# A change to a kernel

A Trainium2 kernel in raw Bass. Each change is traced through the code before it is run; then its result is given, and at the end why.

## The inputs

From the reference program:

~~~python
D_MODEL = 1024
BATCH = 1
SEQ = 1024
DEPTH = 2
N_A = DEPTH // 2
N_B = DEPTH - N_A
D_RNN = D_MODEL
LRU_BLOCK_W = 256
LRU_BLOCKS = D_RNN // LRU_BLOCK_W
CONV_W = 4
LRU_C = 8.0
N_HEADS = 16
HEAD_DIM = D_MODEL // N_HEADS
Q_BLOCK = 128
D_FF = ((8 * D_MODEL + 3 * 256 - 1) // (3 * 256)) * 256
EPS = 1e-6
kernel_name = "hawk_fox_yoco_hybrid"
_drawn_inputs = setup_inputs
def setup_inputs(seed: int = 0) -> dict:
    key = jax.random.key(seed)
    ks = jax.random.split(key, 20)
    f32 = jnp.float32
    nrm = lambda k, shape, fan_in: jax.random.normal(k, shape, f32) * (fan_in ** -0.5)
    gain = lambda k, shape: 1.0 + 0.01 * jax.random.normal(k, shape, f32)
    x = jax.random.normal(ks[0], (BATCH, SEQ, D_MODEL), f32)
    norm_mix = gain(ks[1], (DEPTH, D_MODEL))
    norm_ffn = gain(ks[2], (DEPTH, D_MODEL))
    w_ffn_in = nrm(ks[3], (DEPTH, D_MODEL, 2 * D_FF), D_MODEL)
    w_ffn_out = nrm(ks[4], (DEPTH, D_FF, D_MODEL), D_FF)
    w_rec_in = nrm(ks[5], (N_A, D_MODEL, 2 * D_RNN), D_MODEL)
    conv_w = nrm(ks[6], (N_A, CONV_W, D_RNN), CONV_W)
    conv_b = 0.01 * jax.random.normal(ks[7], (N_A, D_RNN), f32)
    w_lru_gates = nrm(ks[8], (N_A, LRU_BLOCKS, LRU_BLOCK_W, 2 * LRU_BLOCK_W), LRU_BLOCK_W)
    b_lru_gates = 0.01 * jax.random.normal(ks[9], (N_A, LRU_BLOCKS, 2 * LRU_BLOCK_W), f32)
    u = jax.random.uniform(ks[10], (N_A, D_RNN), f32, 0.9, 0.999)
    s = u ** (1.0 / LRU_C)
    lru_param = jnp.log(s) - jnp.log1p(-s)
    w_rec_out = nrm(ks[11], (N_A, D_RNN, D_MODEL), D_RNN)
    norm_kv = gain(ks[12], (D_MODEL,))
    w_kvf = nrm(ks[13], (D_MODEL, 2 * D_MODEL + N_HEADS), D_MODEL)
    b_forget = jnp.linspace(1.0, 5.0, N_HEADS, dtype=f32) + 0.1 * jax.random.normal(ks[14], (N_HEADS,), f32)
    w_q = nrm(ks[15], (N_B, D_MODEL, D_MODEL), D_MODEL)
    w_o = nrm(ks[16], (N_B, D_MODEL, D_MODEL), D_MODEL)
    norm_final = gain(ks[17], (D_MODEL,))
    return {"x": x, "norm_mix": norm_mix, "norm_ffn": norm_ffn, "w_ffn_in": w_ffn_in,
            "w_ffn_out": w_ffn_out, "w_rec_in": w_rec_in, "conv_w": conv_w, "conv_b": conv_b,
            "w_lru_gates": w_lru_gates, "b_lru_gates": b_lru_gates, "lru_param": lru_param,
            "w_rec_out": w_rec_out, "norm_kv": norm_kv, "w_kvf": w_kvf, "b_forget": b_forget,
            "w_q": w_q, "w_o": w_o, "norm_final": norm_final}
def setup_inputs(seed=0):
    import zlib
    import numpy as np
    out = dict(_drawn_inputs(seed))
    spreads = {}
    factors = {'norm_mix': 8.0,
     'norm_ffn': 17.058,
     'b_lru_gates': 8.0,
     'norm_kv': 101.22,
     'norm_final': 189.783,
     'conv_b': 3.266}
    for name, (base, spread) in spreads.items():
        noise = np.random.default_rng([zlib.crc32(name.encode()), seed]).standard_normal(out[name].shape)
        drawn = base * np.exp(spread * noise) if base else spread * noise
        out[name] = __import__('jax').numpy.asarray(drawn.astype(out[name].dtype))
    for name, factor in factors.items():
        out[name] = (out[name] * factor).astype(out[name].dtype)
    return out
~~~

## The kernel

This version passes the check below. Parts that the changes do not touch are left out, as marked.

~~~python
import concourse.bass as bass
from concourse import mybir
from contextlib import ExitStack
F32 = mybir.dt.float32
F32R = mybir.dt.float32r
BF16 = mybir.dt.bfloat16
ALU = mybir.AluOpType
ACT = mybir.ActivationFunctionType
AX = mybir.AxisListType
P = 128
BANK = 512
EPS = 1e-6
# ... lines 13 to 25 left out
    def use(self, name, j, i=0):
        base, order, first, stride = self.segments[name]
        s = order[j]
        per = order.count(s) // stride
        return s, i * per + (base[s] - first * per + order[:j].count(s) + 1)
RANGE_ORDER = [3, 0, 2, 1]
UNIT_STEPS = [
    "T0 T1 X Y p p p p T2 V0 V1 T3 S0 S1 p V2 p V3",
    "O T0 S0 S1 p V0 p",
    "O T0 T1 S0 p V0 T2 S1 p V1 p V2 p",
    "O T0 T1 S0 S1 p V0 p V1 p p",
    "O T0 T1 p p V0 T2 p V1 T3 S0 p V2 S1 p V3",
    "O T0 S0 S1 p V0 p p",
    "O T0 T1 S0 p V0 T2 S1 p V1 p V2 p",
    "O T0 T1 R p p V0 p V1 p",
]
LAST_UNIT_STEPS = [
    "T0 T1 X Y p p p T2 V0 V1 T3 S0 S1 p V2 p V3",
    "O T0 S0 S1 p V0 p",
    "O T0 T1 S0 p V0 T2 S1 p V1 p V2 p",
    "O T0 T1 S0 S1 p V0 p V1 p p",
    "O T0 T1 p p V0 T2 p V1 T3 S0 p V2 S1 V3",
    "O T0 S0 S1 p V0 p p",
    "O T0 T1 S0 p V0 T2 S1 p V1 V2 p",
# ... lines 50 to 55 stand in the diff
LOW_O_AT = {(-1, "S1"): (0, 1), (-1, "B"): (2,), (0, "T2"): (3,), (0, "S1"): (4,), (1, "V0"): (5,),
# ... lines 57 to 64 stand in the diff
    return steps
def hawk_fox_yoco(nc, x, norm_mix, norm_ffn, w_ffn_in, w_ffn_out, w_rec_in, conv_w, conv_b,
                  w_lru_gates, b_lru_gates, lru_param, w_rec_out, norm_kv, w_kvf, b_forget,
                  w_q, w_o, norm_final, out):
    S, D = x.shape[1], x.shape[2]
# ... lines 70 to 74 left out
    HEADS = w_kvf.shape[1] - 2 * D
    HD = D // HEADS
    PAIRS = HEADS * HD // P
# ... lines 78 to 80 left out
    assert KT == 8 and S == 2 * BANK and LW == 2 * P and HD == 64 and FF % (2 * P) == 0
# ... lines 82 to 85 left out
    pieces = Turns(6)
# ... lines 87 to 96 left out
    tiles = Turns(4)
# ... lines 98 to 113 left out
    LRU_STEPS, FORGET_STEPS, INVERSE_USED = 16, 10, 6
# ... lines 115 to 124 left out
    with ExitStack() as life:
        def sb(name, shape, dt, at=life):
            return at.enter_context(nc.sbuf_tensor(name, shape, dt))
        def sem(name):
            return life.enter_context(nc.semaphore(name))
# ... lines 130 to 157 left out
        with ExitStack() as att:
            kh = sb("kh", [P, 2, S], F32R, att)
            kl = sb("kl", [P, 2, S], F32R, att)
# ... lines 161 to 163 left out
            probs = [sb(f"probs{b}", [P, 2, S // (b + 1)], F32, att) for b in range(2)]
# ... lines 165 to 198 left out
        ps = [life.enter_context(nc.psum_tensor(f"ps{s}", [P, S], F32)) for s in range(4)]
        t_ps = [ps[2][:, b * BANK:(b + 1) * BANK] for b in range(2)]
        o_ps = ps[3][:, 0:2 * P]
        f_ps = ps[3][:, BANK:2 * BANK]
# ... lines 203 to 210 left out
        drained = [sem(f"drained{s}") for s in range(4)]
# ... lines 212 to 218 left out
        kq_filled = sem("kq_filled")
        v_filled = sem("v_filled")
        f_drained = sem("f_drained")
# ... lines 222 to 241 left out
        h_ready = sem("h_ready")
        hh_ready = sem("hh_ready")
        hl_ready = sem("hl_ready")
        forget_filled = sem("forget_filled")
# ... lines 246 to 251 stand in the diff
        o_filled = sem("o_filled")
        kh_ready = sem("kh_ready")
        kl_ready = sem("kl_ready")
        kdup_ready = sem("kdup_ready")
        q2_ready = sem("q2_ready")
        w_gained = sem("w_gained")
# ... lines 258 to 351 left out
        GAINED = {"F": lambda i: 1, "K": lambda i: i * 3 + 2, "Q": lambda i: i * 3 + 3, "V": lambda i: i * 3 + 4}
        def mean_of(seg):
            return rstd[:, :], ps[3][:, :]
        def o_part(n):
            return slice(2 * (n % 4), min(2 * (n % 4) + 2, PAIRS - 1)), slice(n // 4 * BANK, (n // 4 + 1) * BANK)
# ... lines 357 to 360 left out
        def s_tile(i, u, half):
            return tiles.use("att", half if u == 0 else 2 * u + half + 1, i)
# ... lines 363 to 366 left out
        def f_before(i):
            return i * 6 + 4
        def kq_count(i, j, half):
            return i * 4 + (2 * j + half + 1)
        def tiles_before(u):
            return sum(range_of(v) + 1 for v in range(u))
        def pt_used_at(i, t):
            u = max(v for v in range(UNITS) if tiles_before(v) <= t)
# ... lines 375 to 380 stand in the diff
        @block.sync
        def _(sp):
            def load(use, src, k=KT, wait=True):
                slot, n = use
# ... lines 385 to 436 left out
            sp.wait_ge(forget_dve, 1)
            sp.dma_start(raw[slot][:, :].rearrange("p (k n) -> p k n", k=KT)[:, :, 0:HEADS],
                         w_kvf[:, 2 * D:].rearrange("(k p) n -> p k n", p=P)).then_inc(loaded[slot], 16)
            for j, (kind, i) in enumerate((("K", 0), ("Q", 0), ("V", 0), ("K", 1), ("Q", 1))):
                if kind == "V":
                    for k in range(KT):
                        slot, n = tiles.use("ffn0E", k)
                        sp.wait_ge(drained[slot], n)
# ... lines 445 to 470 left out
        def _(pool):
# ... lines 472 to 482 left out
            pool.affine_select(out=negsel[:, :], in_=negsel[:, :], compare_op=ALU.not_equal, fill=-1.0, base=0,
                               pattern=[[-1, HEADS]], channel_multiplier=1).then_inc(const_zero, 1)
# ... lines 485 to 490 left out
            def gain_piece(use, gain, n=P):
# ... lines 492 to 495 left out
                pool.tensor_tensor(w, w, g, ALU.mult).then_inc(w_gained, 1)
# ... lines 497 to 508 left out
            def pool_pair(i, uses, next_k=None, with_p=True):
# ... lines 510 to 514 left out
                if with_p:
                    pool.wait_ge(o_added, i * UNITS + 4)
                    gain_piece(uses["nextV"], GAIN["V"])
# ... lines 518 to 520 left out
                    pool.wait_ge(w_gained, GAINED["V"](i + 1) + (next_k is not None))
# ... lines 522 to 531 left out
                    pool.tensor_tensor(sq(seg, 0), sq(seg, 0), sq(seg, k), ALU.add).then_inc(sq_summed, 1)
            sum_squares("start")
            run_squares("recE")
            gain_piece(pieces.use("forget", 0), V_KV, HEADS)
            gain_piece(pieces.use("attA", 0), GAIN["K"])
# ... lines 537 to 542 stand in the diff
            gain_piece(att_uses(0)["K"], GAIN["K"])
            pool.wait_ge(w_gained, GAINED["K"](1))
            pool_pair(0, att_uses(0), att_uses(None, 0, 0)["K"])
            with pool.Fori(0, (PAIRS - 2) // 2 - 1) as it:
# ... lines 547 to 552 left out
            pool_pair(PAIRS - 1, att_uses(PAIRS - 1, None, 1), with_p=False)
# ... lines 554 to 556 left out
        def _(pe):
            halves = [slice(0, BANK), slice(BANK, S)]
            def claim(use):
                slot, n = use
                pe.wait_ge(drained[slot], n - 1)
                return ps[slot]
# ... lines 563 to 601 left out
            def run_stat(seg):
                claim(tiles.use(seg, 8))
                pe.wait_ge(sq_summed, SUMMED[seg] + RUN_SUMS)
                for h in halves:
                    last = pe.matmul(ps[3][:, h], ones[:, :], sq(seg, 0)[:, h], start=True, stop=True)
                last.then_inc(stat_filled, 1)
            def first_part(seg, piece, tile, k, filled=in_filled):
# ... lines 609 to 615 left out
                last = term_product(ps[tile[0]], (*stationary(slot, m, 0, P), hi[:, m, :], lo[:, m, :]),
                                    k == 0, k == KT - 1)
                if k == KT - 1:
                    last.then_inc(filled, 1)
            def out_and_stat(seg, tile_of, firsts):
                for m in range(KT):
                    tile_of(m)
# ... lines 623 to 629 stand in the diff
                    slot, n = pieces.use(piece_seg, m // 4)
                    tile = tiles.use(seg, m)
                    if k == 0:
                        claim(tile)
                    pe.wait_ge(lo_ready[slot], n)
                    last = term_product(ps[tile[0]], (*stationary(slot, k, m % 4, BANK), hi[:, k, :], lo[:, k, :]),
# ... lines 636 to 662 left out
            pe.transpose(ps[3][:, 0:V_ALL], vrow[:, :], ident[0:V_ALL, 0:V_ALL]).then_inc(vec_filled, 1)
# ... lines 664 to 762 left out
            def turn_block(b):
                if b == 0:
                    for m in range(4, 8):
                        slot, n = tiles.use("ffn1Z", 1 + m, GROUPS - 1)
                        pe.wait_ge(drained[slot], n)
# ... lines 768 to 795 left out
            def projection_part(acc, piece, half, k, filled=kq_filled):
                slot, n = piece
                if k == 0:
                    pe.wait_ge(lo_ready[slot], n)
                w_hi, w_lo = stationary(slot, k, 0, P)
                h = halves[half]
                for p, (w, v) in enumerate(((w_hi, xh), (w_hi, xl), (w_lo, xh))):
                    last = pe.matmul(acc, w, v[:, k, h], start=(k == 0 and p == 0), stop=(k == KT - 1 and p == 2))
                if k == KT - 1:
                    last.then_inc(filled, 1)
# ... lines 806 to 821 left out
            def transposes(i, u, m):
                t = tiles_before(u) + m
                if m == 0:
                    for half in range(2):
                        slot, n = s_tile(i, u, half)
                        pe.wait_ge(drained[slot], n)
                if t >= 2 or not (isinstance(i, int) and i == 0):
                    pe.wait_ge(ptl_ready, i * T_PAIR + (t - 1))
                for kb, q0, col in blocks_of(range_of(u), m):
                    for q in range(q0, 2):
                        last = pe.transpose(t_ps[t % 2][:, col + (q - q0) * P:col + (q - q0 + 1) * P],
                                            probs[u % 2][:, q, kb * P:(kb + 1) * P], ident[:, :])
# ... lines 834 to 846 left out
            def head_ready(i, j):
                pe.wait_ge(kdup_ready, i * 2 + (j + 1))
                pe.wait_ge(kl_ready, i * 2 + (j + 1))
                pe.wait_ge(q2_ready, i * 2 + (j + 1))
                pe.wait_ge(ql_ready, i * 2 + (j + 1))
                pe.wait_ge(sel_ready, i * 2 + (j + 1))
# ... lines 853 to 870 stand in the diff
                        for b in range(QB):
                            last = pe.transpose(acc[:, b * P:(b + 1) * P], kv_tmp[:, b * P:(b + 1) * P], ident[:, :])
                        last.then_inc(vt_filled, 1)
                    elif step == "R":
# ... lines 875 to 882 stand in the diff
                    elif step[0] == "T":
                        if (u, m) == (0, 0):
                            pe.wait_ge(f_drained, f_before(i) + 1)
                        transposes(i, u, m)
                    elif step[0] == "V":
                        if (u, m) == (0, 0):
                            pe.wait_ge(drained[vt_tile(i)[0]], vt_tile(i)[1])
                        values(i, u, m)
                    elif step == "p" and not with_p:
                        m, half = EARLY_PARTS[p // (PAIRS - 1)]
                        k = p % (PAIRS - 1)
                        slot, n = pieces.use("attE", m)
                        if k == 0:
                            pe.wait_ge(f_drained, f_read)
                            f += 1
                            f_read = f_before(i) + f
                            pe.wait_ge(lo_ready[slot], n)
                        pe.wait_ge(ol_ready, 4 * half + k // 2 + 1)
                        w_hi, w_lo = stationary(slot, k, 0, P)
                        for q, (w, v) in enumerate(((w_hi, xh), (w_hi, xl), (w_lo, xh))):
                            last = pe.matmul(f_ps, w, v[:, k, halves[half]], start=(k == 0 and q == 0),
# ... lines 904 to 907 left out
                    elif step == "p":
                        if p % KT == 0:
                            pe.wait_ge(f_drained, f_read)
                            f += 1
                            f_read = f_before(i) + f
                        projection_part(f_ps, uses["K" if p < 2 * KT else "Q"], p // KT % 2, p % KT)
                        p += 1
            def wo_part(acc, piece, k0, k1, start=0):
                slot, n = piece
                pe.wait_ge(lo_ready[slot], n)
                for k in range(k0, k1):
                    pe.wait_ge(ol_ready, O_SPLITS if k < PAIRS - 1 else O_SPLITS + 1)
                    w_hi, w_lo = stationary(slot, k, 0, P)
                    for p, (w, v) in enumerate(((w_hi, xh), (w_hi, xl), (w_lo, xh))):
                        for h in halves:
# ... lines 923 to 925 left out
            def wo_tile(m):
# ... lines 927 to 929 left out
                if m == 2:
                    pe.wait_ge(f_drained, f_before(PAIRS - 1) + 2 + len(EARLY_PARTS))
                    wo_part(ps[tile[0]], piece, PAIRS - 1, PAIRS).then_inc(out_filled, 1)
                elif m < 2:
# ... lines 934 to 948 stand in the diff
                    pair(it * 2 + (d + 1), att_uses(None, it, d))
            pair(PAIRS - 1, att_uses(PAIRS - 1, None, 1), with_p=False)
            out_and_stat("attE", wo_tile, ffn_firsts(1))
            ffn(1)
        @block.scalar
        def _(act):
            def split_hi(use, free, gain=None, k0=0, k1=KT, scaled=None):
                slot, n = use
                if k0 == 0:
                    if scaled is None:
                        act.wait_ge(loaded[slot], n * 16)
                    else:
                        act.wait_ge(w_gained, scaled)
                    if free is not None:
                        act.wait_ge(*free)
                if gain is None:
                    act.activation(wh[slot][:, :], raw[slot][:, :], ACT.Copy).then_inc(hi_ready[slot], 1)
                    return
                for k in range(k0, k1):
                    last = act.activation(wh[slot][:, k * P:(k + 1) * P], raw[slot][:, k * P:(k + 1) * P],
                                          ACT.Copy, scale=vec[:, gain + k:gain + k + 1])
                if k1 == KT:
                    last.then_inc(hi_ready[slot], 1)
            def halves_of_resid(seg, k):
                slot, t = tiles.use(seg, k)
                act.wait_ge(drained[slot], t)
                m = feature(seg, k)
                xh = x_halves(seg)[0]
                if seg in X_GAIN:
                    g = X_GAIN[seg] + m
                    act.activation(xh[:, m, :], resid[:, m, :], ACT.Copy,
                                   scale=vec[:, g:g + 1]).then_inc(xh_ready, 1)
                else:
                    act.activation(xh[:, m, :], resid[:, m, :], ACT.Copy).then_inc(xh_ready, 1)
# ... lines 983 to 987 left out
            def root(seg):
                slot, n = tiles.use(seg, 8)
                act.wait_ge(drained[slot], n)
# ... lines 991 to 999 left out
            act.wait_ge(drained[3], 1)
# ... lines 1001 to 1006 left out
            act.activation(lru[:, 1, :], lru[:, 0, :], ACT.Exp).then_inc(lru_step, 1)
            act.wait_ge(lru_step, 3)
            act.activation(lru[:, 3, :], lru[:, 2, :], ACT.Ln).then_inc(lru_step, 1)
            split_hi(pieces.use("recA", 3), (in_filled, 1))
            root("start")
            def conv_high(b, t):
                act.wait_ge(conv_ready, b * 2 + (t + 1))
                act.activation(ch[:, t, :], tmp[1 + 2 * t][:, :], ACT.Copy).then_inc(ch_ready, 1)
            def gate_gelu(seg, b, t):
                slot, n = tiles.use(seg, gate_tile(seg, t), b)
                act.wait_ge(drained[slot], n)
                act.activation(gelu[:, t, :], gelu[:, t, :], ACT.Gelu_apprx_tanh).then_inc(gelu_ready, 1)
            def lru_gates(seg, first, b, t, at=None, between=None):
# ... lines 1020 to 1028 left out
                act.activation(at[0][:, :], ps[r_slot][:, :], ACT.Sigmoid,
                               bias=vec[:, bass.ds(b * 4 + (bias + 2 + t), 1)]).then_inc(drained[r_slot], 1)
                act.wait_ge(gates_filled, b * 4 + (2 * t + 2))
                act.activation(at[2][:, :], ps[i_slot][:, :], ACT.Sigmoid,
                               bias=vec[:, bass.ds(b * 4 + (bias + t), 1)]).then_inc(drained[i_slot], 1)
                act.wait_ge(drained[r_slot], tiles.use(seg, first + 2 * t, b)[1])
                act.activation(at[1][:, :], at[0][:, :], ACT.Tanh,
                               scale=lru[:, 0, bass.ds(b * 2 + t, 1)]).then_inc(lru_act, 1)
                act.wait_ge(lru_act, b * 6 + (3 * t + 1))
                act.activation(at[0][:, :], at[0][:, :], ACT.Exp,
                               scale=lru[:, 1, bass.ds(b * 2 + t, 1)]).then_inc(lru_act, 1)
# ... lines 1040 to 1042 left out
            def y_high(b, t):
                act.wait_ge(y_ready, b * 2 + (t + 1))
                act.activation(yh[:, t, :], gelu[:, t, :], ACT.Copy).then_inc(yh_ready, 1)
# ... lines 1046 to 1084 left out
            def last_y_high(t):
                act.wait_ge(y_ready, (BLOCKS - 1) * 2 + (t + 1))
                act.activation(ch[:, t, :], gelu[:, t, :], ACT.Copy).then_inc(yh_ready, 1)
# ... lines 1088 to 1101 left out
            def ffn(f):
                seg0, seg = f"ffn{f}A", f"ffn{f}L"
                def silu(sg, tile, grp, t):
                    slot, n = tiles.use(sg, tile, grp)
                    act.wait_ge(drained[slot], n)
                    act.activation(ffn_tmp[f][t][:, :], ffn_tmp[f][t][:, :], ACT.Silu).then_inc(silu_ready, 1)
                def h_high(grp, t):
                    act.wait_ge(h_ready, grp * 2 + (2 * f * GROUPS + t + 1))
                    act.activation(hidden_h[f][:, t, :], ffn_tmp[f][2 + t][:, :], ACT.Copy).then_inc(hh_ready, 1)
                def keep_rows(blocks):
                    for b in blocks:
                        slot, _ = turn_tile(b)
                        act.wait_ge(turned, b + 1)
                        act.activation(token_rows(b), by_block(ps[slot][:, :]), ACT.Copy).then_inc(drained[slot], 1)
# ... lines 1116 to 1122 left out
                def body(grp, last):
# ... lines 1124 to 1134 left out
                    if last:
                        split_hi(pieces.use(f"ffn{f}E", 0), FFN_END[f][0])
                    else:
                        split_hi(pieces.use(seg, 0, grp + 1), ffn_free(f, 0, grp + 1))
# ... lines 1139 to 1141 left out
                    if last:
                        split_hi(pieces.use(f"ffn{f}E", 1), FFN_END[f][1])
                    else:
                        split_hi(pieces.use(seg, 1, grp + 1), ffn_free(f, 1, grp + 1))
# ... lines 1146 to 1149 left out
            epilogue("recE", [lambda: split_hi(pieces.use("ffn0A", 0), FFN_START[0][0]),
                              lambda: split_hi(pieces.use("ffn0A", 1), FFN_START[0][1])],
                     lambda: split_hi(pieces.use("ffn0A", 2), FFN_START[0][2]))
            ffn(0)
            epilogue("ffn0E", [lambda: split_hi(pieces.use("forget", 0), (gates_filled, 4 * BLOCKS),
# ... lines 1155 to 1168 stand in the diff
                for j in range(2):
                    mine = slice(j * HD, (j + 1) * HD)
                    last = act.activation(kh[mine, j, :], kv_tmp[mine, :], ACT.Copy)
                last.then_inc(kh_ready, 1)
                act.wait_ge(kh_ready, i + 1)
# ... lines 1174 to 1189 stand in the diff
                act.wait_ge(v_filled, 2 * PAIRS - 1 + n // 4)
                act.activation(xh[:, ks, h], resid[:, ks, h], ACT.Copy).then_inc(oh_ready, 1)
            def exponentials(i, u, half):
                n, w = 2 * u + half, (2 * range_of(u) + half + 1) * P
                slot, _ = s_tile(i, u, half)
                col = u // RANGES * QB + 2 * range_of(u) + half
                act.wait_ge(nmax_ready, i * 2 * QB + (n + 1))
                if u == 0 and not (isinstance(i, int) and i == 0):
# ... lines 1198 to 1200 left out
                act.activation(probs[u % 2][:, half, 0:w], ps[slot][:, 0:w], ACT.Exp,
                               bias=nmax[:, n:n + 1], accum_out=rsum[:, col:col + 1]).then_inc(drained[slot], 1)
            def rinv_broadcast(i):
                act.wait_ge(rinv_stored, i * 16 + 16)
                if not (isinstance(i, int) and i == 0):
                    act.wait_ge(o_scaled, i)
                for j in range(2):
# ... lines 1208 to 1215 stand in the diff
                    if step == "X":
                        act.wait_ge(vt_filled, i + 1)
                        slot, _ = vt_tile(i)
                        src = ps[slot][:, :].rearrange("p (b j d) -> p j b d", b=QB, j=2)
                        act.activation(vs[:, 0, :, 0, :], src[:, 0], ACT.Copy)
                        act.activation(vs[:, 1, :, 0, :], src[:, 1], ACT.Copy).then_inc(vh_ready, 1)
                    elif step[0] == "S":
                        exponentials(i, u + 1, m)
                    elif step[0] == "T":
# ... lines 1225 to 1229 left out
                        act.activation(pth[t % 2][:, 0:width], t_ps[t % 2][:, 0:width], ACT.Copy).then_inc(pth_ready, 1)
                    elif step == "O":
# ... lines 1232 to 1234 left out
                        act.activation(o_low[(u - 1) % 2][:, :], o_ps[HD:P, :], ACT.Copy).then_inc(o_low_ready, 1)
                    if with_p and (u, step) in HI_AT:
                        kind = HI_AT[u, step]
                        split_hi(uses[kind], att_free(kind, i),
                                 scaled=GAINED[kind[-1]](i + 1))
# ... lines 1240 to 1244 left out
                    if (u, step) == (UNITS - 1, "R"):
                        act.wait_ge(drained[rsum_tile(i)[0]], rsum_tile(i)[1])
# ... lines 1247 to 1262 left out
            act.activation(xh[:, PAIRS - 1, :], resid[:, PAIRS - 1, :], ACT.Copy).then_inc(oh_ready, 1)
# ... lines 1264 to 1274 left out
            for b in range(QB):
                slot, n = tiles.use("ffn1E", b)
                act.wait_ge(drained[slot], n)
# ... lines 1278 to 1283 left out
        def _(dve):
            def split_lo(use, gain=None, k0=0, k1=KT):
                slot, n = use
                if k0 == 0:
                    dve.wait_ge(hi_ready[slot], n)
                if gain is None:
                    dve.tensor_tensor(wl[slot][:, :], raw[slot][:, :], wh[slot][:, :].bitcast(F32),
                                      ALU.subtract).then_inc(lo_ready[slot], 1)
                    return
                for k in range(k0, k1):
                    c = slice(k * P, (k + 1) * P)
                    last = dve.scalar_tensor_tensor(out=wl[slot][:, c], in0=raw[slot][:, c],
                                                    scalar=vec[:, gain + k:gain + k + 1],
                                                    in1=wh[slot][:, c].bitcast(F32), op0=ALU.mult, op1=ALU.subtract)
                if k1 == KT:
                    last.then_inc(lo_ready[slot], 1)
# ... lines 1300 to 1311 left out
            def mean_square(seg):
# ... lines 1313 to 1315 left out
                dve.tensor_scalar(mean, total, 1.0 / D, EPS, ALU.mult, ALU.add).then_inc(drained[slot], 1)
# ... lines 1317 to 1320 left out
            def scaled(dst, tile, filled, count):
                slot, n = tile
                dve.wait_ge(filled, count)
                dve.tensor_tensor(dst, ps[slot][:, :], rstd[:, :], ALU.mult).then_inc(drained[slot], 1)
            def add_tile(tile, m, count):
                slot, _ = tile
                dve.wait_ge(out_filled, count)
                dve.tensor_tensor(resid[:, m, :], ps[slot][:, :], resid[:, m, :], ALU.add).then_inc(drained[slot], 1)
            for k in range(KT):
                slot, _ = tiles.use("start", k)
                dve.wait_ge(xt_filled, k + 1)
                dve.tensor_copy(resid[:, k, :], ps[slot][:, :]).then_inc(drained[slot], 1)
                if k == 0:
                    dve.wait_ge(vec_filled, 1)
                    dve.tensor_copy(vec[:, :], ps[3][:, 0:V_ALL]).then_inc(drained[3], 1)
                    dve.wait_ge(drained[3], 1)
# ... lines 1337 to 1346 left out
            steps = [2]
            def lru_next(ins, more=1):
                ins.then_inc(lru_step, 1)
                steps[0] += more
                dve.wait_ge(lru_step, steps[0])
# ... lines 1352 to 1368 left out
            def conv_scaled(seg, b, t):
                slot, n = tiles.use(seg, t, b)
                return drained[slot], n
# ... lines 1372 to 1391 left out
            def lru_input(seg, first, b, t, at, summed):
                i_slot, i_n = tiles.use(seg, first + 2 * t + 1, b)
                dve.wait_ge(drained[i_slot], i_n)
# ... lines 1395 to 1408 left out
            def lru_scan(seg, first, b, t, at=None):
# ... lines 1410 to 1415 left out
                dve.wait_ge(drained[i_slot], i_n)
# ... lines 1417 to 1518 left out
            dve.memset(raw[slot][:, :], 0.0).then_inc(forget_dve, 1)
# ... lines 1520 to 1532 left out
            def ffn(f):
# ... lines 1534 to 1536 left out
                def hidden(sg, tile, grp, t):
                    use = tiles.use(sg, tile, grp)
                    scaled(ffn_tmp[f][2 + t][:, :], use, in_filled, grp * 4 + (IN_FFN[f] + 2 * t + 2))
                    dve.wait_ge(drained[use[0]], use[1])
# ... lines 1541 to 1555 left out
                def body(grp, last):
# ... lines 1557 to 1566 left out
                    if last:
                        split_lo(pieces.use(f"ffn{f}E", 0))
                    else:
                        split_lo(pieces.use(seg, 0, grp + 1))
                    gate(tile_seg, last_in(tile_seg, 10), grp, 1)
                    if last:
                        split_lo(pieces.use(f"ffn{f}E", 1))
                    else:
                        split_lo(pieces.use(seg, 1, grp + 1))
# ... lines 1576 to 1580 left out
            epilogue("recE", 8 * (BLOCKS - 1), [lambda: split_lo(pieces.use("ffn0A", 0)),
                                                lambda: split_lo(pieces.use("ffn0A", 1))],
                     lambda: split_lo(pieces.use("ffn0A", 2)))
            ffn(0)
            epilogue("ffn0E", OUT_FFN[0] + 8 * (GROUPS - 1), [lambda: split_lo(pieces.use("forget", 0)),
                                                              lambda: split_lo(pieces.use("attA", 0))],
# ... lines 1587 to 1593 stand in the diff
                done[0] += 1
                dve.wait_ge(forget_dve, done[0])
# ... lines 1596 to 1602 stand in the diff
                    dve.scalar_tensor_tensor(out=q_tmp[:, h], in0=bank, scalar=float(HD) ** -0.5, in1=rstd[:, h],
                                             op0=ALU.mult, op1=ALU.mult).then_inc(f_drained, 1)
            def low_k(i, j):
                mine = slice(j * HD, (j + 1) * HD)
                dve.wait_ge(kh_ready, i + 1)
                dve.tensor_tensor(kl[mine, j, :], kv_tmp[mine, :], kh[mine, j, :].bitcast(F32),
                                  ALU.subtract).then_inc(kl_ready, 1)
            def low_q(i, j):
                mine, other = slice(j * HD, (j + 1) * HD), slice((1 - j) * HD, (2 - j) * HD)
                dve.wait_ge(qh_ready, i * 2 + (j + 1))
                dve.tensor_tensor(qs[other, j, :], q_tmp[mine, :], qs[mine, j, :].bitcast(F32),
                                  ALU.subtract).then_inc(ql_ready, 1)
            def first_half_tile(j, half):
                project_half(j, half, kq_count(0, j, half), False)
            f_slot, f_n = tiles.use("forget", 0)
            first_half_tile(0, 0)
            dve.wait_ge(forget_filled, 1)
            dve.tensor_tensor(z, ps[f_slot][0:HEADS, :], rstd[0:HEADS, :], ALU.mult).then_inc(drained[f_slot], 1)
            dve.wait_ge(drained[f_slot], f_n)
# ... lines 1622 to 1659 stand in the diff
                        h = slice(half * BANK, (half + 1) * BANK)
                        dve.wait_ge(kl_ready, i * 2 + 2)
                        dve.wait_ge(v_filled, i * 2 + (half + 1))
                        dve.tensor_tensor(kv_tmp[:, h], f_bank(step), rstd[:, h], ALU.mult).then_inc(f_drained, 1)
                    elif step == "Y":
                        slot, _ = vt_tile(i)
                        dve.wait_ge(vh_ready, i + 1)
                        src = ps[slot][:, :].rearrange("p (b j d) -> p j b d", b=QB, j=2)
                        dve.tensor_tensor(vs[:, 0, :, 1, :], src[:, 0], vs[:, 0, :, 0, :].bitcast(F32), ALU.subtract)
                        dve.tensor_tensor(vs[:, 1, :, 1, :], src[:, 1], vs[:, 1, :, 0, :].bitcast(F32),
                                          ALU.subtract).then_inc(drained[slot], 1)
                    elif step[0] == "S":
# ... lines 1672 to 1674 left out
                        dve.tensor_reduce(nmax[:, n:n + 1], ps[slot][:, 0:wide], AX.X, ALU.max,
                                          negate=True).then_inc(nmax_ready, 1)
                    elif step[0] == "T":
# ... lines 1678 to 1694 left out
                    elif step == "R":
# ... lines 1696 to 1699 left out
                        dve.reciprocal(rinv_rows[:, :], ps[slot][0:2 * QB, 0:P]).then_inc(drained[slot], 1)
                    elif step == "p" and not with_p:
                        p += 1
                        if p % (PAIRS - 1) == 0:
                            n = p // (PAIRS - 1)
                            m, half = EARLY_PARTS[n - 1]
# ... lines 1706 to 1708 left out
                            dve.tensor_tensor(resid[:, m, h], f_ps, resid[:, m, h], ALU.add).then_inc(f_drained, 1)
# ... lines 1710 to 1742 left out
            def add_rows(b):
                slot, _ = tiles.use("ffn1E", b)
                dve.wait_ge(out_filled, OUT_FFN[1] + 8 * (GROUPS - 1) + b + 1)
                dve.wait_ge(drained[turn_tile(b)[0]], turn_tile(b)[1])
                dve.tensor_tensor(token_rows(b), by_block(ps[slot][:, :]), token_rows(b),
                                  ALU.add).then_inc(drained[slot], 1)
# ... lines 1749 to 1780 left out
~~~

## The check

Each version is built for the chip and then run in the instruction-level simulator with its race detector on. The run must end, and the outputs must be finite and agree with the reference within bounds. A version can fail by a data race, a semaphore race, a deadlock, NaN or inf, wrong values, a read of memory that it has not written, or a refusal by the build. The simulator fills memory that was never written with NaN and refuses most reads of bytes that still belong to an earlier tile. The race detector takes semaphore waits and drains, with what follows from them, as order. Queue order serves between TensorE's matmuls and transposes, except in the row-tile case below; on another engine it does not order a compute instruction's write after an earlier compute instruction's read, whatever the distance. It also counts as data races, when nothing orders them, two engines on one PSUM bank and 32-partition quadrant, reads included; two matmuls from different row tiles of one tiling mode into one bank and quadrant; and two Pool instructions in which different Q7 cores both read or both write the same 16 partitions, the cores being counted from each operand's start partition. A wait on an engine's compute instruction covers its earlier compute instructions. Most reads of SBUF or PSUM bytes last written under another tensor's name are refused, padding included.

## Change 1, to the kernel above

~~~diff
--- before.py
+++ after.py
@@ -50,6 +50,7 @@
     "O T0 T1 R p V0 p V1 p",
 ]
 PAIR_START = "A S0 S1 B"
+FIRST_START = "A B S0 S1"
 EARLY_PARTS = [(0, 0), (1, 0), (0, 1), (1, 1)]
 HIGH_O_AT = {(-1, "S1"): (0, 1), (-1, "B"): (2,), (0, "Y"): (3,), (0, "T3"): (4,), (1, "S1"): (5,),
              (2, "T1"): (6,), (2, "S1"): (7,)}
@@ -57,8 +58,10 @@
             (2, "V0"): (6,), (2, "V2"): (7,)}
 HI_AT = {(-1, "A"): "K", (1, "T0"): "Q", (5, "T0"): "nextV"}
 LO_AT = {(-1, "S1"): "K", (1, "V0"): "Q", (5, "V0"): "nextV"}
-def pair_steps(with_p):
-    steps = [(-1, s) for s in PAIR_START.split()]
+def is_first(i):
+    return isinstance(i, int) and i == 0
+def pair_steps(with_p, first):
+    steps = [(-1, s) for s in (FIRST_START if first else PAIR_START).split()]
     for u, unit in enumerate(UNIT_STEPS if with_p else LAST_UNIT_STEPS):
         steps += [(u, s) for s in unit.split()]
     steps.append((len(UNIT_STEPS), "O"))
@@ -246,6 +249,7 @@
         forget_dve = sem("forget_dve")
         forget_act = sem("forget_act")
         c_ready = sem("c_ready")
+        kl_zeroed = sem("kl_zeroed")
         vt_filled = sem("vt_filled")
         s_filled = sem("s_filled")
         t_filled = sem("t_filled")
@@ -375,6 +379,8 @@
             if t - tiles_before(u) == range_of(u):
                 return o_filled, i * UNITS + (u + 1)
             return pt_used, i * (T_PAIR - UNITS) + (t + 1 - u)
+        def first_bank(j, half):
+            return ps[2 - j][:, half * BANK:(half + 1) * BANK]
         def f_bank(step):
             return t_ps[0] if step == "A" else f_ps
         block = life.enter_context(nc.Block())
@@ -537,6 +543,11 @@
             gain_piece(pieces.use("attA", 1), GAIN["Q"])
             run_squares("ffn0E")
             gain_piece(pieces.use("attA", 2), GAIN["V"])
+            pool.wait_ge(w_gained, GAINED["V"](0))
+            pool.wait_ge(forget_filled, 1)
+            for j in range(2):
+                pool.memset(kl[(1 - j) * HD:(2 - j) * HD, j, :].bitcast(F32), 0.0).then_inc(kl_zeroed, 1)
+                pool.wait_ge(kl_zeroed, j + 1)
             pool.wait_ge(c_ready, 1)
             pool.wait_ge(w_gained, GAINED["V"](0))
             select(0)
@@ -623,7 +634,7 @@
                 for k in range(KT):
                     for piece, tile, filled in firsts:
                         first_part(seg, piece, tile, k, filled)
-                    if k == 4:
+                    if k == 4 and seg != "ffn0E":
                         run_stat(seg)
             def out_epilogue(seg, piece_seg, hi, lo, ready, count, firsts):
                 def part(m, k):
@@ -853,18 +864,20 @@
             def pair(i, uses, with_p=True):
                 p = f = 0
                 f_read = f_before(i)
-                for u, step in pair_steps(with_p):
+                for u, step in pair_steps(with_p, is_first(i)):
                     m = int(step[1]) if len(step) > 1 else 0
                     if step in "AB":
                         half = "AB".index(step)
                         if step == "B":
                             pe.wait_ge(f_drained, f_before(i))
+                            if is_first(i):
+                                pe.wait_ge(forget_dve, INVERSE_USED)
+                        elif is_first(i):
+                            pe.wait_ge(f_drained, 2)
                         for k in range(KT):
                             projection_part(f_bank(step), uses["V"], half, k, v_filled)
                         f += 1
                         f_read = f_before(i) + f
-                        if half == 0:
-                            head_ready(i, 0)
                     elif step == "X":
                         acc = claim(vt_tile(i))
                         pe.wait_ge(f_drained, f_before(i) + 2)
@@ -875,8 +888,10 @@
                         acc = claim(rsum_tile(i))
                         pe.transpose(acc[0:2 * QB, 0:P], rsum[:, :], ident[:, :]).then_inc(rsum_turned, 1)
                     elif step[0] == "S":
-                        if u == -1 and m == 0 and isinstance(i, int) and i == 0:
-                            pe.wait_ge(c_ready, 2)
+                        if u == -1 and m == 0:
+                            head_ready(i, 0)
+                            if is_first(i):
+                                pe.wait_ge(c_ready, 2)
                         if m == 0 and u + 1 == RANGES:
                             head_ready(i, 1)
                         scores(i, u + 1, m)
@@ -934,15 +949,14 @@
                     wo_part(claim(tile), piece, PAIRS - 1, PAIRS, PAIRS - 1).then_inc(out_filled, 1)
                 else:
                     wo_part(claim(tile), piece, 0, PAIRS).then_inc(out_filled, 1)
-            pe.wait_ge(drained[3], tiles.use("ffn0E", 8)[1])
             for j in range(2):
+                slot, n = tiles.use("ffn0E", 7 - j)
+                pe.wait_ge(drained[slot], n)
                 for half in range(2):
-                    if j == 1:
-                        pe.wait_ge(f_drained, half + 1)
                     for k in range(KT):
-                        projection_part(ps[3][:, halves[half]], pieces.use("attA", j), half, k)
-            pe.wait_ge(f_drained, 4)
-            pe.wait_ge(forget_dve, INVERSE_USED)
+                        projection_part(first_bank(j, half), pieces.use("attA", j), half, k)
+                    if (j, half) == (0, 0):
+                        run_stat("ffn0E")
             pair(0, att_uses(0))
             with pe.Fori(0, (PAIRS - 2) // 2) as it:
                 for d in range(2):
@@ -1155,14 +1169,14 @@
                                                 scaled=GAINED["F"](0)),
                                lambda: split_hi(pieces.use("attA", 0), ATT_START[0], scaled=GAINED["K"](0))],
                      lambda: split_hi(pieces.use("attA", 1), ATT_START[1], scaled=GAINED["Q"](0)))
+            split_hi(pieces.use("attA", 2), (kq_filled, 2), scaled=GAINED["V"](0))
             act.wait_ge(forget_dve, 3)
             e = rinv[0:HEADS, :]
             act.activation(e, e, ACT.Exp).then_inc(forget_act, 1)
             act.wait_ge(forget_dve, 4)
-            act.activation(ps[1][0:HEADS, :], probs[0][0:HEADS, 0, :], ACT.Ln).then_inc(forget_act, 1)
+            act.activation(ps[0][0:HEADS, :], probs[0][0:HEADS, 0, :], ACT.Ln).then_inc(forget_act, 1)
             act.wait_ge(forget_act, 2)
-            act.activation(ps[2][0:HEADS, :], ps[1][0:HEADS, :], ACT.Exp, scale=-1.0).then_inc(forget_act, 1)
-            split_hi(pieces.use("attA", 2), (kq_filled, 2), scaled=GAINED["V"](0))
+            act.activation(ps[3][0:HEADS, :], ps[0][0:HEADS, :], ACT.Exp, scale=-1.0).then_inc(forget_act, 1)
             def high_k(i, drains):
                 act.wait_ge(s_filled, i * 2 * QB)
                 act.wait_ge(f_drained, drains)
@@ -1174,16 +1188,18 @@
                 for j in range(2):
                     mine, other = slice(j * HD, (j + 1) * HD), slice((1 - j) * HD, (2 - j) * HD)
                     act.activation(kh[other, j, :], kh[mine, j, :].bitcast(F32), ACT.Copy).then_inc(kdup_ready, 1)
-            high_k(0, 2)
-            act.wait_ge(forget_dve, FORGET_STEPS)
-            act.activation(kl[0:HEADS, 1, :], e, ACT.Copy)
-            act.activation(kl[HD:HD + HEADS, 0, :], e, ACT.Copy).then_inc(c_ready, 1)
             def high_q(i, drains):
                 act.wait_ge(f_drained, drains)
                 for j in range(2):
                     mine = slice(j * HD, (j + 1) * HD)
                     act.activation(qs[mine, j, :], q_tmp[mine, :], ACT.Copy).then_inc(qh_ready, 1)
                     act.activation(q2[mine, j, :], q_tmp[mine, :], ACT.Copy).then_inc(q2_ready, 1)
+            high_k(0, 2)
+            high_q(0, f_before(0))
+            act.wait_ge(kl_zeroed, 2)
+            act.wait_ge(forget_dve, FORGET_STEPS)
+            act.activation(kl[0:HEADS, 1, :], e, ACT.Copy)
+            act.activation(kl[HD:HD + HEADS, 0, :], e, ACT.Copy).then_inc(c_ready, 1)
             def high_o(n):
                 ks, h = o_part(n)
                 act.wait_ge(o_scaled, ks.stop)
@@ -1208,8 +1224,9 @@
                     act.dma_start(rinv[j * HD:(j + 1) * HD, :],
                                   rinv_dram[j:j + 1, :].broadcast_to([HD, S])).then_inc(rinv_loaded, 16)
             def pair(i, uses, with_p=True):
-                high_q(i, f_before(i))
-                for u, step in pair_steps(with_p):
+                if not is_first(i):
+                    high_q(i, f_before(i))
+                for u, step in pair_steps(with_p, is_first(i)):
                     if step == "p":
                         continue
                     m = int(step[1]) if len(step) > 1 else 0
@@ -1587,7 +1604,7 @@
                      lambda: split_lo(pieces.use("attA", 1)))
             z, e = probs[1][0:HEADS].rearrange("p a n -> p (a n)"), rinv[0:HEADS, :]
             one_e, over = probs[0][0:HEADS, 0, :], probs[0][0:HEADS, 1, :]
-            log, inverse = ps[1][0:HEADS, :], ps[2][0:HEADS, :]
+            log, inverse = ps[0][0:HEADS, :], ps[3][0:HEADS, :]
             done = [1]
             def chain(ins):
                 ins.then_inc(forget_dve, 1)
@@ -1596,7 +1613,7 @@
             def project_half(j, half, count, pair_bank=True):
                 h = slice(half * BANK, (half + 1) * BANK)
                 dve.wait_ge(kq_filled, count)
-                bank = f_ps if pair_bank else ps[3][:, h]
+                bank = f_ps if pair_bank else first_bank(j, half)
                 if j == 0:
                     dve.tensor_tensor(kv_tmp[:, h], bank, rstd[:, h], ALU.mult).then_inc(f_drained, 1)
                 else:
@@ -1622,38 +1639,40 @@
             dve.wait_ge(bforget_loaded, 16)
             chain(dve.tensor_scalar(z, z, bforget[:, 0:1], None, ALU.add))
             chain(dve.scalar_tensor_tensor(out=e, in0=z, scalar=-1.0, in1=z, op0=ALU.mult, op1=ALU.min))
-            dve.memset(kl[HD:P, 0, :].bitcast(F32), 0.0)
-            dve.memset(kl[0:HD, 1, :].bitcast(F32), 0.0)
+            split_lo(pieces.use("attA", 2))
+            first_half_tile(0, 1)
             dve.wait_ge(forget_act, 1)
             chain(dve.tensor_scalar(one_e, e, 1.0, None, ALU.add))
             chain(dve.scalar_tensor_tensor(out=over, in0=one_e, scalar=-1.0, in1=e, op0=ALU.add, op1=ALU.subtract))
-            first_half_tile(0, 1)
+            first_half_tile(1, 0)
             dve.wait_ge(forget_act, 3)
             chain(dve.tensor_tensor(over, over, inverse, ALU.mult))
             assert done[0] == INVERSE_USED, done
             chain(dve.tensor_tensor(over, log, over, ALU.subtract))
             chain(dve.scalar_tensor_tensor(out=z, in0=z, scalar=0.0, in1=over, op0=ALU.min, op1=ALU.subtract))
             chain(dve.memset(one_e, 1.0))
-            first_half_tile(1, 0)
-            split_lo(pieces.use("attA", 2))
+            first_half_tile(1, 1)
             chain(dve.tensor_tensor_scan(e, one_e, z, 0.0, ALU.mult, ALU.add))
             assert done[0] == FORGET_STEPS, done
-            first_half_tile(1, 1)
+            for j in range(2):
+                low_k(0, j)
             dve.wait_ge(c_ready, 1)
             c_high = kl[0:HEADS, 1, :].bitcast(F32)
             dve.tensor_tensor(kl[32:32 + HEADS, 1, :], e, c_high, ALU.subtract)
             dve.tensor_tensor(kl[HD + 32:HD + 32 + HEADS, 0, :], e, c_high, ALU.subtract).then_inc(c_ready, 1)
+            for j in range(2):
+                low_q(0, j)
             def low_o(n):
                 ks, h = o_part(n) if n < O_SPLITS else (PAIRS - 1, slice(0, S))
                 dve.wait_ge(oh_ready, n + 1)
                 dve.tensor_tensor(xl[:, ks, h], resid[:, ks, h], xh[:, ks, h].bitcast(F32),
                                   ALU.subtract).then_inc(ol_ready, 1)
             def pair(i, uses, with_p=True):
-                for j in range(2):
+                for j in range(0 if is_first(i) else 2):
                     low_k(i, j)
                     low_q(i, j)
                 p = 0
-                for u, step in pair_steps(with_p):
+                for u, step in pair_steps(with_p, is_first(i)):
                     m = int(step[1]) if len(step) > 1 else 0
                     if step in "AB":
                         half = "AB".index(step)
~~~

### Trace

1. Hunks in order.
- `FIRST_START = "A B S0 S1"`, `is_first`, and `pair_steps(with_p, first)`: pair 0 issues both V halves before its scores.
- New semaphore `kl_zeroed`.
- `first_bank(j, half)`: `ps[2 - j]`, so K in `ps[2]` and Q in `ps[1]`, one bank per half.
- Pool: two memsets of `kl` after `w_gained` 4 and `forget_filled` 1.
- `out_and_stat`: no statistic for `ffn0E` at k == 4.
- PE `pair`: new waits at A and B; `head_ready(i, 0)` moves to S0.
- PE first projections: four separate banks, with `run_stat("ffn0E")` after (0, 0).
- ACT: `attA` 2 split earlier; `log` in `ps[0]`, `inverse` in `ps[3]`; `high_q(0)` ahead of the `c_ready` writes.
- DVE: same bank moves, `kl` memsets removed, `attA` 2 split earlier, `low_k`/`low_q` of pair 0 hoisted.

2. Deferred statistic: can PE block before `run_stat`? Part (0, 0) needs `lo_ready` of `attA` 0. ACT and DVE produce that in the list argument of `epilogue("ffn0E", ...)`, beside the `forget` split. That list must finish before the statistic, since the `recE` call has the same form and its list feeds `ffn0A` 0 and 1, the first parts issued before `run_stat` at k == 4. `attA` 1, the last argument, is needed only at j = 1, after `run_stat`. `sq_summed` comes from Pool's `run_squares`, which waits for nothing from the projections in print. No cycle appears.

3. Does (0, 0) read unfinished `xh`/`xl`? All eight `first_part` calls for `forget` precede it on PE and use the same halves for every k. The projection needs nothing newer.

4. Bank ownership for the first projections. `slot, n = tiles.use("ffn0E", 7 - j)` waits on the drains of tiles 7 and 6, while the banks are fixed as `ps[2]` and `ps[1]`. That is sound if tiles 7 and 6 lie in slots 2 and 1 and `forget` lies elsewhere, in slot 0. The segment orders are left out. The statistic is in `ps[3]`, and `run_stat` claims it by `drained[3] >= n - 1`. The new constants agree with one rotation, and nothing printed contradicts it.

5. `f_drained` by hand. DVE runs `first_half_tile` in order (0,0), (0,1), (1,0), (1,1), giving 1, 2, 3, 4. Each waits `kq_count(0, j, half)` = 1, 2, 3, 4, which PE issues in the same order. No bank is reused among the four, so dropping the old `f_drained, half + 1` waits is safe. `f_before(0)` = 4.

6. Step A writes `t_ps[0]`, bank 0 of `ps[2]`. Its wait `f_drained, 2` covers both K reads. `inverse` no longer lies there, so the old order after its reads is not needed.

7. Step B writes `f_ps`, bank 1 of `ps[3]`. `inverse` spans `ps[3][0:16, :]`, both banks. Could B meet ACT's write or DVE's read? `pe.wait_ge(forget_dve, INVERSE_USED)` waits for 6. DVE counts: starts at 1, bias 2, `e` 3, `one_e` 4, `over` 5, product with `inverse` 6. The write precedes that read through `forget_act` 3. The statistic's reader on DVE comes before `rstd` and so before ACT writes `inverse`. Closed. `o_ps` in bank 0 is written later on PE, so it is covered too.

8. `log` in `ps[0]`. ACT writes it after `forget_dve` 4, which follows DVE's read of `z` from the forget tile and all earlier tile additions. DVE reads it at count 7. The first score tile on PE waits `c_ready, 2`, issued by DVE after count 10. Q in `ps[1]` is drained by `f_drained` 4, earlier on DVE than `c_ready` 2, so S0 is covered. Each DVE operation has only one PSUM input: `over, inverse` and `log, over` pair SBUF with PSUM.

9. `attA` 2 split. ACT waits `kq_filled, 2`, PE's K halves, which need only the `ps[2]` drain and `attA` 0. `GAINED["V"](0)` = 4 is Pool's gain after `run_squares`. Then `forget_dve` 3 arrives, because DVE increments it before its own `split_lo(attA 2)`. DVE next waits `kq_filled` 2, then `forget_act` 1, which ACT issues after its split. No circular wait.

10. The middle of the chain. DVE waits `kq_filled` 3 before `forget_act` 3; PE's j = 1 does not wait on ACT's forget work. PE's A then needs `f_drained` 2 and `lo_ready`, B needs 4 and `forget_dve` 6. DVE reaches 10, then `low_k` needs `kh_ready` 1. ACT's `high_k(0, 2)` and `high_q(0, 4)` need `f_drained` 2 and 4, both already on their way. ACT then waits `kl_zeroed` 2 and `forget_dve` 10, giving `c_ready` 1. DVE gives 2, then `low_q`. Pool's `select(0)` needs `c_ready` 1. PE reaches S0 with every count of `head_ready(0, 0)`.

11. Pair 0 order on DVE and ACT. DVE at A waits `kl_ready` 2, already given by hoisted `low_k`, then `v_filled` 1 and 2; PE has A and B ahead of S0. `kv_tmp` is overwritten only after `low_k`, which waited for `kh_ready`, so ACT's reads are finished as well. `range(0 if is_first(i) else 2)` avoids doubled increments; ACT skips `high_q` likewise. Loop pairs are not pair 0, so keep "A S0 S1 B", and `head_ready` remains between A and S0.

12. The new `kl` writes. Pool zeroes partitions 64–127 of block 0 and 0–63 of block 1, exactly the regions of the removed DVE memsets. DVE's `low_k` writes the opposite halves, so no overlap. ACT writes rows 0–15 and 64–79 after `kl_zeroed, 2`; DVE's rows 32 and 96 follow `c_ready` 1. PE reads after `c_ready` 2. The bitcast memset on SBUF is legal for Pool, with `kl_zeroed` waited between.

13. Is the memory behind `kl` free that early? `kl` lives in the `att` scope and may share bytes with earlier buffers. `forget_filled` covers PE's FFN output matmuls, hence the ACT and DVE writers that fed them; `w_gained` 4 covers Pool's square sums. What it does not cover is `run_stat("ffn0E")`, now issued after `forget_filled`, which reads `sq(seg, 0)`. If that buffer shared bytes with `kl`, a race would follow. The definition of `sq` and the layout are left out, so no overlap is shown. The older DVE memset was later than the statistic, so this order is loosened.

14. Weighing. Counts, banks and wait chains close. The riskiest new access is Pool's memset of `kl`, ordered by `pool.wait_ge(forget_filled, 1)` against PE's FFN reads and by `act.wait_ge(kl_zeroed, 2)` against later writers. The residual risk is a data race through unseen aliasing or an unseen slot order. The forecast is a pass.

Verdict before the run: it passes the check (chance of passing: 69 in 100).

### Result

The version passed the check. It also gave the right result on a Trainium2 chip.

## Why change 1 passed

A near version failed with a data race:

~~~text
RaceCondition: Serialization hazard (Pool instruction with Q7 core 4 writing SBUF partitions 64-79 then Pool instruction with Q7 core 0 writing SBUF partitions 64-79): the earlier instruction is Pool instruction #38 and engine Pool is only synchronized with Pool instructions through #36 when the current instruction issues; two Q7 cores both reading, or both writing, the same 16 SBUF partitions at the same time can corrupt data and hang the Pool engine (seen on trn2 hardware). Make the Pool engine wait for the earlier instruction's completion before it issues the current one.
Earlier instruction:
[cut]
~~~

From that version to this one:

~~~diff
--- before.py
+++ after.py
@@ -544,7 +544,9 @@
             run_squares("ffn0E")
             gain_piece(pieces.use("attA", 2), GAIN["V"])
+            pool.wait_ge(w_gained, GAINED["V"](0))
             pool.wait_ge(forget_filled, 1)
-            pool.memset(kl[HD:P, 0, :].bitcast(F32), 0.0)
-            pool.memset(kl[0:HD, 1, :].bitcast(F32), 0.0).then_inc(kl_zeroed, 1)
+            for j in range(2):
+                pool.memset(kl[(1 - j) * HD:(2 - j) * HD, j, :].bitcast(F32), 0.0).then_inc(kl_zeroed, 1)
+                pool.wait_ge(kl_zeroed, j + 1)
             pool.wait_ge(c_ready, 1)
             pool.wait_ge(w_gained, GAINED["V"](0))
@@ -1195,5 +1197,5 @@
             high_k(0, 2)
             high_q(0, f_before(0))
-            act.wait_ge(kl_zeroed, 1)
+            act.wait_ge(kl_zeroed, 2)
             act.wait_ge(forget_dve, FORGET_STEPS)
             act.activation(kl[0:HEADS, 1, :], e, ACT.Copy)
~~~

The place most easily broken is the pair of new Pool memsets of `kl`. In a Pool compute instruction the Q7 cores are counted from the operand's start partition. For j = 0 the operand `kl[HD:P, 0, :]` starts at 64, so core 0 writes partitions 64-79; an earlier instruction starting at partition 0 has core 4 on those same 16. The message states the rule: the Pool engine must wait for the earlier instruction's completion first.

The near version had only `pool.wait_ge(forget_filled, 1)`, a PE count, before the memset. The message reports core 4 and then core 0 both writing partitions 64-79, with Pool synchronized only through #36 when #38 was the earlier instruction. The earlier writer is likely the last multiply of `gain_piece(pieces.use("attA", 2), GAIN["V"])`, since the names are cut.

`pool.wait_ge(w_gained, GAINED["V"](0))` waits for 4, which that multiply's increment supplies, and covers earlier Pool work. Inside the loop `pool.wait_ge(kl_zeroed, j + 1)` separates the two memsets and separates the second from what follows. ACT now waits `kl_zeroed, 2`, the total of two increments, before it writes `kl`. The GPSIMD page agrees that consecutive Pool instructions are no barrier between cores.

The trace in hindsight. The forecast was right. Step 12 came nearest: it noted `kl_zeroed` "waited between", but closed on legality and overlap. Step 9 used `w_gained` 4 only for ACT's split, and step 13 only for "Pool's square sums". No step named the hazard of Q7 cores counted from start partition 64, or the wait before the first memset as its guard.

One clause of step 9 is false: PE's K halves do not need only the `ps[2]` drain and `attA` 0. PE issues `run_stat("ffn0E")` between them, so `kq_filled` 2 also needs that statistic's `drained[3]` and `sq_summed` waits. The step's conclusion of no circular wait stands, as the run ended. Steps 4 and 13 rested on left-out lines: the `ffn0E` segment order and the layout behind `kl` and `sq`. The pass settles in the simulator that neither breaks this version.

To carry over. When work moves to Pool on operands that start at a partition other than 0, map the Q7 cores from each operand's start and, where different cores both read or both write the same 16 partitions, check that a completion wait or an explicit drain separates it from the Pool instructions before and after it.
